# A change to a kernel

A Trainium2 kernel in raw Bass. Each change is traced through the code before it is run; then its result is given, and at the end why.

## The inputs

From the reference program:

~~~python
D_MODEL = 1024
BATCH = 1
SEQ = 512
DEPTH = 2
EXPAND = 2
D_INNER = EXPAND * D_MODEL
N_MEM = 256
EPS = 1e-6
NEG = -1e30
BIG = 1e30
POOL_WINDOWS = (2, 4, 8, 16)
POOL_WIDTH = 3 * D_INNER // 8
POOL_GROUP = POOL_WIDTH // len(POOL_WINDOWS)
RET_HEADS = 4
RET_DK = 128
RET_DV = 192
RET_CHUNK = 128
ROPE_BASE = 10000.0
MEM_HEADS = 4
MEM_DH = 128
MEM_WIDTH = MEM_HEADS * MEM_DH
NSA_HEADS = 12
NSA_KV = 2
NSA_HPG = NSA_HEADS // NSA_KV
NSA_DH = 128
CMP_BLOCK = 32
CMP_STRIDE = 16
CMP_HIDDEN = 256
SLC_BLOCK = 64
SLC_TOPK = 8
WINDOW = 512
NSA_QBLOCK = 32
REL_BUCKETS = 32
REL_MAX_DIST = 128
EVEN_SPLITS = (POOL_WIDTH, RET_HEADS * RET_DK, RET_HEADS * RET_DK, RET_HEADS * RET_DV, MEM_WIDTH, D_INNER)
ODD_SPLITS = (NSA_HEADS * NSA_DH,) + (NSA_KV * NSA_DH,) * 6 + (3 * NSA_HEADS, MEM_WIDTH, D_INNER)
EVEN_COLS = sum(EVEN_SPLITS)
ODD_COLS = sum(ODD_SPLITS)
DEPTH_2 = 1
FOURIER_WIDTH = D_MODEL // 2
FOURIER_GROUPS = 4
SSM_WIDTH = D_MODEL // 2
SSM_GROUP_CH = 16
def setup_inputs(seed=0):
    out = dict(first_inputs(seed))
    for name, value in second_inputs(seed + 1).items():
        if name != "x":
            out[name + "_2"] = value
    return out
def setup_inputs(seed=0):
    import zlib
    import numpy as np
    out = dict(_drawn_inputs(seed))
    spreads = {}
    factors = {'mem_norm_g': 5.456,
     'od_cmp_pe': 2.803,
     'od_cmp_b1': 46.024,
     'mix_norm_g_2': 2.912,
     'ssm_A_re_2': 64.0,
     'router_group_b_2': 15.666,
     'router_expert_b_2': 20.141,
     'final_norm_g_2': 8.107,
     'ssm_B_re_2': 2.764,
     'ssm_B_im_2': 2.688,
     'ssm_C_re_2': 2.878,
     'ssm_C_im_2': 2.97,
     'ffn_norm_g_2': 4.013}
    for name, (base, spread) in spreads.items():
        noise = np.random.default_rng([zlib.crc32(name.encode()), seed]).standard_normal(out[name].shape)
        drawn = base * np.exp(spread * noise) if base else spread * noise
        out[name] = __import__('jax').numpy.asarray(drawn.astype(out[name].dtype))
    for name, factor in factors.items():
        out[name] = (out[name] * factor).astype(out[name].dtype)
    return out
~~~

## The kernel

This version passes the check below. Parts that the changes do not touch are left out, as marked.

~~~python
from contextlib import ExitStack, contextmanager
import numpy as np
import concourse.bass as bass
from concourse import mybir
ALU = mybir.AluOpType
ACT = mybir.ActivationFunctionType
AX_X = mybir.AxisListType.X
F32 = mybir.dt.float32
F32R = mybir.dt.float32r
I32 = mybir.dt.int32
U32 = mybir.dt.uint32
P = 128
S = 512
NT = S // P
D = 1024
KD = D // P
# ... lines 17 to 23 left out
MH, MDH, N_MEM = 4, 128, 256
MT = N_MEM // P
D_IN = 2048
KI = D_IN // P
NH, NKV, DH = 12, 2, 128
HPG = NH // NKV
NCMP = 31
CMP_HID = 256
NBUCKET = 32
FW, FG = 512, 4
SG, SC, SN = 32, 16, 64
GP = SG // 2
L = 8
NCH = S // L
EG, EPG, NE = 8, 8, 64
DE = 512
KE = DE // P
# ... lines 41 to 44 left out
SLOT = 4096
RING, NRING = 0, 3
# ... lines 47 to 50 left out
Z0 = U0 + 8192
C0 = Z0 + 17408
N0 = C0 + 2520
TOTAL = N0 + SLOT
ROUTE = Z0 + 16640
def shape_constants():
# ... lines 57 to 71 left out
    for w in WINDOWS:
        cur = ((t >= s) & (t - s < w)).astype(np.float64)
        first = cur / np.minimum(t + 1, w) - (s == t)
# ... lines 75 to 102 left out
def view(k, off, *shape):
    n = int(np.prod(shape))
    ap = [t[:, off - lo:off - lo + n] for lo, hi, t in k.mem if lo <= off and off + n <= hi][0]
    if len(shape) == 2:
        return ap.rearrange("p (a b) -> p a b", a=shape[0])
    if len(shape) == 3:
        return ap.rearrange("p (a b c) -> p a b c", a=shape[0], b=shape[1])
    if len(shape) == 4:
        return ap.rearrange("p (a b c d) -> p a b c d", a=shape[0], b=shape[1], c=shape[2])
    return ap
# ... lines 113 to 124 left out
class Counter:
    def __init__(self, sem):
        self.sem, self.n = sem, 0
# ... lines 128 to 131 left out
class Kernel:
    def __init__(self, nc, ctx, dram, out):
# ... lines 134 to 136 left out
        base = nc.sbuf_base - 4 * TOTAL
        self.u_parts = nc.alloc_sbuf_tensor_at("u_parts", [P, 2 * KD * S], F32R, offset=base + 4 * U0).ap().rearrange(
            "p (i k s) -> p i k s", i=2, k=KD)
# ... lines 140 to 145 left out
        self.slot_table = nc.alloc_sbuf_tensor_at("slot_table", [P, 2 * NT * NE], F32R, offset=base + 4 * (C0 + 1792)
                                                  ).ap().rearrange("p (i m e) -> p i m e", i=2, m=NT)
        self.picks = nc.alloc_sbuf_tensor_at("picks", [P, NT * FOUR * SLOTS], F32R, offset=base + 4 * (Z0 + 10240)
                                             ).ap().rearrange("p (m e s) -> p m e s", m=NT, e=FOUR)
        self.picks0 = nc.alloc_sbuf_tensor_at("picks0", [P, NT * 512], F32R, offset=base + 4 * (Z0 + 14336)
# ... lines 151 to 156 stand in the diff
        self.ps = ctx.enter_context(nc.psum_tensor("ps", [P, 8, 512], F32))
        self.phase_sems, self.old_sems, self.now_open = [], [], None
        self.w_loaded = [self.lasting_sem(f"w_loaded{i}") for i in range(NRING)]
        self.chunk_used = self.lasting_sem("chunk_used")
# ... lines 161 to 164 left out
        self.g_mem = gains[:, 2 * KD:3 * KD]
# ... lines 166 to 168 left out
    def lasting_sem(self, name):
        return self.ctx.enter_context(self.nc.semaphore(name))
    def sem(self, name):
        s = self.nc.alloc_semaphore(name)
        self.phase_sems.append(s)
        return s
# ... lines 175 to 190 left out
    def link(self, eng, ins, which=None):
        c = which or self.dve_step
# ... lines 193 to 207 stand in the diff
    for c in range(2):
        cols("mix_out", d["w_out_2"][0], 512 * c, 512)
    return w
PHASES = ["mem_in", "even_in", "even_mix", "even_out", "odd_in", "nsa", "odd_out", "mix_in", "ssm", "mix_mid",
          "mix_out"]
SPLIT_PHASES = ("even_in", "even_out", "odd_in", "odd_out", "mix_in")
HALF = KD // 2
# ... lines 215 to 217 left out
EVEN_IN = column_blocks(("za", 0, 768, 384, False), ("rq", 768, 512, 512, False), ("rk", 1280, 512, 512, False),
# ... lines 219 to 225 left out
def load_weights(k, eng, phase, upto=None):
    at = PHASES.index(phase)
    while k.next_chunk < (len(k.chunks) if upto is None else upto):
        n = k.next_chunk
        use = PHASES.index(k.chunks[n][0])
        if (n >= NRING and PHASES.index(k.chunks[n - NRING][0]) > at
                or any(at <= PHASES.index(x) < use for x in SPLIT_PHASES)):
# ... lines 233 to 239 stand in the diff
def first_chunk(k, phase):
    return [i for i, c in enumerate(k.chunks) if c[0] == phase][0]
def wait_chunk(k, eng, n):
    eng.wait_ge(k.w_loaded[n % NRING], 16 * (n // NRING + 1))
class Group:
    def __init__(self, i, n, what, col, width, turned, t, last, done, evac, place):
        self.i, self.n, self.what, self.col, self.width, self.turned, self.t = i, n, what, col, width, turned, t
        self.last, self.done, self.evac, self.place = last, done, evac, place
        self.bank = i % 8
def plan(table, first, row_tiles, on_act):
    groups, done, place = [], 0, {"act": 0, "dve": 0}
    base_col = {}
    for c, (what, lo, n, turned) in enumerate(table):
        base_col.setdefault(what, lo)
        tiles = n // P if turned else row_tiles
        for t in range(tiles):
            last = t == tiles - 1
            done += 0 if last else 1
            eng = "act" if what in on_act else "dve"
            place[eng] += 1
            groups.append(Group(len(groups), first + c, what, lo - base_col[what], n, turned, t, last, done, eng,
                                place[eng]))
    return groups
class Projection:
    def __init__(self, k, name, table, first, row_tiles, on_act, uT, n_tok):
        self.k, self.uT, self.n_tok = k, uT, n_tok
        self.groups = plan(table, first, row_tiles, on_act)
        self.group_done = k.sem(name + "_group_done")
        self.emptied = {"act": k.sem(name + "_emptied_by_act"), "dve": k.sem(name + "_emptied_by_dve")}
    def tensor(self, pe, between=None):
        k = self.k
        for g in self.groups:
            if between:
                between(g.i)
            if g.t == 0:
                wait_chunk(k, pe, g.n)
            if g.i >= 8:
                old = self.groups[g.i - 8]
                pe.wait_ge(self.emptied[old.evac], old.place)
            w = view(k, k.slot(g.n), KD, g.width)
            for kk in range(KD):
                if g.turned:
                    mm = pe.matmul(k.ps[:, g.bank, 0:self.n_tok], w[:, kk, g.t * P:(g.t + 1) * P],
                                   self.uT[:, kk, :], start=kk == 0, stop=kk == KD - 1)
                else:
                    mm = pe.matmul(k.ps[:, g.bank, 0:g.width], self.uT[:, kk, g.t * P:(g.t + 1) * P],
                                   w[:, kk, :], start=kk == 0, stop=kk == KD - 1)
            mm.then_inc(k.chunk_used if g.last else self.group_done, 1)
    def wait_group(self, eng, g):
        if g.last:
            eng.wait_ge(self.k.chunk_used, g.n + 1)
        else:
            eng.wait_ge(self.group_done, g.done)
class SplitGroup:
    def __init__(self, i, n, block, part, ends, what, col, width, turned, t, evac, place):
        self.i, self.n, self.block, self.part, self.ends = i, n, block, part, ends
# ... lines 296 to 313 stand in the diff
        if by_tile:
            self.groups.sort(key=lambda g: (g.block, g.t, g.part) if g.block == 0 else (g.block, g.part, g.t))
            for i, g in enumerate(self.groups):
                g.i = i
        self.upto = [1 + max(g.i for g in self.groups if g.n == n) for n in range(len(self.table))]
        self.loaded = [k.sem(f"{name}_piece_loaded{i}") for i in range(2)]
        self.high, self.low = k.sem(name + "_high_ready"), k.sem(name + "_low_ready")
        self.group_done = k.sem(name + "_group_done")
        self.emptied = {"act": k.sem(name + "_emptied_by_act"), "dve": k.sem(name + "_emptied_by_dve")}
    def raw(self, n):
        w = self.table[n][2]
        o = KD * PIECE * (n % 2)
        return self.k.w_raw[:, o:o + HALF * w].rearrange("p (k n) -> p k n", k=HALF)
    def part(self, n, i):
        w, o = self.table[n][2], KD * PIECE * (2 * ((n + self.flip) % 2) + i)
# ... lines 329 to 336 stand in the diff
                sp.wait_ge(self.after.low, len(self.after.table) - 1 + n)
            self.begin(sp, n)
    def scalar_split(self, act, n):
        if n < len(self.table):
            act.wait_ge(self.loaded[n % 2], 16 * (n // 2 + 1))
            if n >= 2:
                act.wait_ge(self.group_done, self.upto[n - 2])
            elif self.after:
                act.wait_ge(self.after.group_done, self.after.upto[n - 2])
            act.copy(self.part(n, 0), self.raw(n)).then_inc(self.high, 1)
    def vector_split(self, dve, n):
        if n < len(self.table):
# ... lines 349 to 354 stand in the diff
        for g in self.groups:
            if g.t == 0 and g.part == 0 and left:
                left(g.block - 1)
            if g.t == 0 and g.part and guest:
                for bank in range(4 * ((g.block + 1) % 2), 4 * ((g.block + 1) % 2) + 4):
                    if bank in in_bank:
                        pe.wait_ge(self.emptied[in_bank[bank].evac], in_bank[bank].place)
# ... lines 362 to 366 left out
            if g.part == 0 and g.bank in in_bank:
                old = in_bank[g.bank]
# ... lines 369 to 376 stand in the diff
                    pe.wait_ge(columns.low, ku + 1)
                for x, y in ((0, 0), (0, 1), (1, 0)):
                    first, last = ku == 0 and x + y == 0, ku == KD - 1 and x == 1
# ... lines 380 to 383 left out
            mm.then_inc(self.group_done, 1)
            if columns and g.n == 0:
                columns.turn_column(pe, HALF + g.t)
    def wait_group(self, eng, g):
        eng.wait_ge(self.group_done, g.i + 1)
class Norm:
    def __init__(self, k, name, src, T, uT=None, gT=None, scratch=None, stat=0, prior=None, dst=None):
        self.k, self.src, self.T, self.uT, self.gT, self.scratch = k, src, T, uT, gT, scratch
        self.dst = src if dst is None else dst
# ... lines 393 to 397 left out
        self.normed, self.turned, self.ready = k.sem(name + "_normed"), k.sem(name + "_turned"), k.sem(name + "_uT")
        self.low = k.sem(name + "_low_ready")
# ... lines 400 to 423 left out
        for kk in range(KD):
# ... lines 425 to 434 left out
    def turned_to(self, kk):
        if self.T == MT:
            return self.k.ps[:, kk // 2, 256 * (kk % 2):256 * (kk % 2) + 256]
        return self.k.ps[:, kk, :]
    def scalar_high(self, act, ks):
        for kk in ks:
            act.wait_ge(self.turned, kk + 1)
            act.activation(self.k.u_parts[:, 0, kk, :], self.k.ps[:, kk, :], ACT.Copy,
                           scale=self.gT[:, kk:kk + 1]).then_inc(self.ready, 1)
    def vector_low(self, dve, ks):
        for kk in ks:
            dve.wait_ge(self.ready, kk + 1)
            dve.scalar_tensor_tensor(out=self.k.u_parts[:, 1, kk, :], in0=self.k.ps[:, kk, :],
                                     scalar=self.gT[:, kk:kk + 1], in1=self.k.u_parts[:, 0, kk, :].bitcast(F32),
                                     op0=ALU.mult, op1=ALU.subtract).then_inc(self.low, 1)
# ... lines 450 to 457 stand in the diff
        self.h = view(k, H0, NT, D)
        self.squares = view(k, Y0, D)
# ... lines 460 to 467 left out
    def sync(self, sp):
        for g, row in zip(self.gains, self.rows):
            sp.dma_start(g, row.to_broadcast([P, D])).then_inc(self.g_in, 16)
# ... lines 471 to 484 left out
    def scalar_high(self, act, t):
        for j in range(2):
            act.wait_ge(self.turned, 2 * t + j + 1)
            act.copy(self.k.u_parts[:, 0, 4 * j:4 * j + 4, t * P:(t + 1) * P], self.bank(t, j)).then_inc(self.high, 1)
# ... lines 489 to 530 left out
    def vector_low(self, dve, t):
        for j in range(2):
            dve.wait_ge(self.high, 2 * t + j + 1)
            dst = [self.k.u_parts[:, i, 4 * j:4 * j + 4, t * P:(t + 1) * P] for i in range(2)]
# ... lines 535 to 571 left out
    def tensor(self, pe, t, part):
        if part == 0 and t == 0:
            self.turn(pe, t)
        if part == (1 if self.double else 0) and t + 1 < NT:
            self.turn(pe, t + 1)
        if part == 0:
            pe.wait_ge(self.low, 2 * (t + 1))
# ... lines 579 to 588 left out
class Prep:
    def __init__(self, k):
# ... lines 591 to 594 left out
        self.raw, self.ldt = view(k, U0 + 4096, 3, P), view(k, U0 + 4480, 2)
# ... lines 596 to 608 left out
def cmul(k, eng, o_re, o_im, a_re, a_im, b_re, b_im, tmp, step=None):
# ... lines 610 to 615 left out
MEM_KV_E = [("mk_e", 0, 512, True), ("mv_e", 512, 512, False)]
MEM_KV_O = [("mk_o", 0, 512, True), ("mv_o", 512, 512, False)]
# ... lines 618 to 624 stand in the diff
    k.mv = [view(k, Z0 + 10240, MT, 512), view(k, Z0 + 12288, MT, 512)]
    const_loaded, ident_loaded, gain_loaded = (k.sem(n) for n in ("const_loaded", "ident_loaded", "gain_loaded"))
    pp = Prep(k)
    table, hot, tab = view(k, Y0 + 2048, NH), view(k, Y0 + 2064, 2048), view(k, Y0 + 4112, 2048)
    bias_in, masked, t_done, t_out = (k.sem("bias_" + n) for n in ("loaded", "mask_row", "biased", "negated"))
# ... lines 630 to 640 stand in the diff
        @block.sync
        def _(sp):
            mem_r = d["mem"][0].rearrange("(m p) n -> p m n", p=P)
            x_r = d["x"][0].rearrange("(m p) n -> p m n", p=P)
            for m in range(MT):
                sp.dma_start(mem_nat[:, m, :], mem_r[:, m, :]).then_inc(mem_loaded[m], 16)
            sp.dma_start(k.ident, d["ident"]).then_inc(ident_loaded, 16)
            q = 2 * GP
            sp.dma_start(pp.raw[0:q, 0, :], d["ssm_A_re_2"][0].rearrange("d (q a) n -> (d q) (a n)", a=2)).then_inc(pp.raw_in, 16)
            sp.dma_start(pp.raw[0:q, 1, :], d["ssm_A_im_2"][0].rearrange("d (q a) n -> (d q) (a n)", a=2)).then_inc(pp.raw_in, 16)
            sp.dma_start(pp.ldt[0:q, :], d["ssm_log_dt_2"][0].rearrange("d (q a) -> (d q) a", a=2)).then_inc(pp.raw_in, 16)
            with nc.allow_non_contiguous_dma(reason="a norm's gains, one per partition"):
# ... lines 653 to 659 stand in the diff
                for dr in range(2):
                    for twice in range(2):
                        sp.dma_start(pp.Cn[:, 2 * i + dr, :, twice, :],
                                     d[n][0, dr].rearrange("(t g) c n -> (g c) t n", t=4)).then_inc(pp.c_in, 16)
            for i, n in enumerate(("ssm_B_re_2", "ssm_B_im_2")):
# ... lines 665 to 675 stand in the diff
            sp.dma_start(k.e_dram, view(k, Z0 + 1024, 4096)).then_inc(pp.stored, 16)
# ... lines 677 to 684 left out
        def _(pe):
# ... lines 686 to 695 left out
            for c in range(4):
                mm = pe.matmul(k.ps[0:NH, 4 + c, :], table[0:NBUCKET + 1, :], hot[0:NBUCKET + 1, 512 * c:512 * c + 512],
# ... lines 698 to 718 stand in the diff
            norm_m.scalar_root(act)
# ... lines 720 to 726 stand in the diff
                               k.ps[0:NH, 4 + 2 * c:6 + 2 * c, :], ACT.Copy, scale=-1.0).then_inc(t_out, 1)
            act.wait_ge(norm_m.squared, MT)
            act.wait_ge(pp.ang_ok, 1)
# ... lines 730 to 745 stand in the diff
                k.link(dve, dve.tensor_scalar(o, i, s1, s2, op0, op1) if op1 else dve.tensor_scalar(o, i, s1, None, op0))
            def tt(o, a, b, op):
                k.link(dve, dve.tensor_tensor(o, a, b, op))
            def empty(groups):
                for g in groups:
                    kv.wait_group(dve, g)
                    dst = k.mk[g.what == "mk_o"]
                    dve.tensor_copy(dst[:, g.t, :], k.ps[:, g.bank, 0:N_MEM]).then_inc(kv.emptied["dve"], 1)
# ... lines 754 to 767 stand in the diff
            dve.wait_ge(pp.raw_in, 48)
            dve.tensor_copy(pp.raw[0:2 * GP, 2, :].rearrange("p (a n) -> p a n", a=2),
                            spread(pp.ldt[0:2 * GP, :], 2, SN)).then_inc(pp.spread, 1)
            norm_m.vector_mean(dve)
            norm_m.vector_scale(dve)
# ... lines 773 to 778 stand in the diff
            ts(r["n"], r["th"], 1.0 / (TWO_PI_HI + TWO_PI_LO), ROUND, ALU.mult, ALU.add)
            ts(r["n"], r["n"], ROUND, None, ALU.subtract)
# ... lines 781 to 815 left out
            src = (cos, sin)
            for i in range(3):
                dst = (pp.zz[:, 2 * (i % 2), :], pp.zz[:, 2 * (i % 2) + 1, :])
                cmul(k, dve, *dst, *src, *src, pp.tmp32)
                src = dst
# ... lines 821 to 836 left out
            cmul(k, dve, pp.Bb[:, 0, :, :], pp.Bb[:, 1, :, :], pp.Br[:, 0, :, :], pp.Br[:, 1, :, :],
                 spread(r["c_re"], 2, SC), spread(r["c_im"], 2, SC), pp.tmpB)
# ... lines 839 to 844 stand in the diff
    za = view(k, H0, NT, POOL_W)
# ... lines 846 to 862 left out
    with k.block() as block:
# ... lines 864 to 875 left out
        def _(sp):
            sp.dma_start(view(k, Z0 + 14336, 1024), d["rot"]).then_inc(rot_loaded, 16)
            pr.sync(sp, 2)
        @block.tensor
        def _(pe):
            for kk in range(HALF):
                turn.turn_column(pe, kk)
            def guest(block, bank):
# ... lines 884 to 893 left out
            def left(block):
                if 1 <= block <= 4:
                    pe.wait_ge(w_out, 4 * block)
# ... lines 897 to 922 left out
        def _(dve):
# ... lines 924 to 927 left out
            for g in pr.groups:
# ... lines 929 to 950 left out
                else:
                    dst = za if g.what == "za" else rv
                    ins = dve.tensor_copy(dst[:, g.t, g.col:g.col + g.width], bank)
                ins.then_inc(pr.emptied["dve"], 1)
class MemAttention:
    def __init__(self, k, name, layer, xqT, scratch, stat, turn_banks=(2, 3), mix_banks=(4, 5)):
        self.k, self.mk, self.mv, self.xqT = k, k.mk[layer], k.mv[layer], xqT
        self.turn_banks, self.mix_banks = turn_banks, mix_banks
        self.p = view(k, scratch, 3, N_MEM)
        self.pT = view(k, scratch + 3 * N_MEM, 2, MT, P)
        self.st = view(k, stat, 4, 4)
        self.y = view(k, Y0, NT, D_IN)
        self.scored, self.low, self.exped, self.turned, self.copied, self.mixed, self.stored = (
            k.sem(f"{name}_{n}") for n in ("scored", "low", "exped", "turned", "copied", "mixed", "stored"))
        self.steps = [(h, t) for h in range(MH) for t in range(NT)]
# ... lines 966 to 969 left out
    def tensor(self, pe, guest=None):
# ... lines 971 to 999 left out
    def scalar(self, act, guest=None):
# ... lines 1001 to 1012 left out
    def vector(self, dve, guest=None):
# ... lines 1014 to 1037 left out
def even_mix(k):
# ... lines 1039 to 1050 left out
    mv = view(k, k.misc + 1456, 2, NT, 2)
# ... lines 1052 to 1055 left out
    decay_in, turned, copied_a, copied_v, scored, decayed, mixed, ln_in, ln_root, ln_taken, ln_inverse = (
        k.sem("ret_" + n) for n in ("decay", "turned", "copied_act", "copied_dve", "scored", "decayed", "mixed",
                                    "moments", "root", "centred", "inverse"))
# ... lines 1059 to 1066 left out
    with k.block() as block:
        @block.sync
        def _(sp):
            sp.dma_start(view(k, U0 + 4096, 2048), d["decay"]).then_inc(decay_in, 16)
            sp.dma_start(view(k, Z0 + 13312, 1536), d["band"]).then_inc(band_in, 16)
            sp.dma_start(pool_w[0:PH], d["ev_pool_w"][0].rearrange("g (h c) n -> c g h n", h=2)).then_inc(pool_w_in, 16)
            sp.dma_start(pscale, d["ev_pool_scale"].to_broadcast([P, POOL_W])).then_inc(pscale_in, 16)
            load_weights(k, sp, "even_mix")
            for n in range(2):
                ahead.begin(sp, n)
        @block.tensor
        def _(pe):
            for i in range(2 * RH):
                src = rq if i % 2 == 0 else rk
# ... lines 1081 to 1236 left out
def out_projection(k, name, h_dram, spill, gains, loaded_ahead, split_ahead, table=False):
    nc = k.nc
    y = view(k, Y0, NT, D_IN)
    parts = (k.u_parts, k.u_parts2)
    h = view(k, H0, NT, D)
    turned, high, low, loaded, added, spilled = (
        k.sem(f"{name}_{n}") for n in ("turned", "y_high", "y_low", "h_loaded", "added", "spilled"))
# ... lines 1244 to 1249 left out
    if table:
        k.next_pr = SplitProjection(k, "mix", MIX_IN, k.d["w_in_2"][0], ("gate",), after=pr,
                                    by_tile=True)
# ... lines 1253 to 1256 left out
        def _(sp):
            pr.sync(sp, loaded_ahead)
            sp.wait_ge(turned, KI)
            tail.sync(sp)
        @block.gpsimd
        def _(pool):
            pool.dma_start(h, h_dram.rearrange("(m p) n -> p m n", p=P)).then_inc(loaded, 16)
            if table:
                read_out_table(k, pool, tab_in, tab_step)
            if spill is not None:
                pool.wait_ge(added, NT * D // 512)
                pool.dma_start(spill.rearrange("(m p) n -> p m n", p=P), h).then_inc(spilled, 16)
# ... lines 1269 to 1334 left out
        rows = k.d["od_w_in"][0].rearrange("(k p) n -> p k n", p=P)
        self.src = [rows[:, :, lo:lo + LATE_W] for _, lo, _ in ODD_LATE]
        self.units = [(j, what, turned, t) for j, (what, _, turned) in enumerate(ODD_LATE)
                      for t in range(LATE_W // P if turned else NT)]
        self.upto = [sum(u[0] <= j for u in self.units) for j in range(len(ODD_LATE))]
        self.loaded = [k.sem(f"late_piece_loaded{i}") for i in range(2)]
        self.high, self.low, self.done, self.emptied = (
            k.sem("late_" + n) for n in ("high_ready", "low_ready", "done", "emptied"))
    def raw(self, j):
        o = KD * PIECE * (j % 2)
        return self.k.w_raw[:, o:o + KD * LATE_W].rearrange("p (k n) -> p k n", k=KD)
    def part(self, j, i):
        o = KD * PIECE * (2 * (j % 2) + i)
        return self.k.w_parts[:, o:o + KD * LATE_W].rearrange("p (k n) -> p k n", k=KD)
    def sync(self, sp):
        for j, src in enumerate(self.src):
            if j < 2:
                sp.wait_ge(self.pr.low, len(self.pr.table) - 1 + j)
            else:
                sp.wait_ge(self.low, j - 1)
            sp.dma_start(self.raw(j), src).then_inc(self.loaded[j % 2], 16)
    def scalar_split(self, act, j):
        act.wait_ge(self.loaded[j % 2], 16 * (j // 2 + 1))
        if j < 2:
            act.wait_ge(self.pr.group_done, self.pr.upto[j - 2])
        else:
            act.wait_ge(self.done, self.upto[j - 2])
        act.copy(self.part(j, 0), self.raw(j)).then_inc(self.high, 1)
# ... lines 1363 to 1367 left out
        j, _, turned, _ = self.units[i]
# ... lines 1369 to 1390 left out
        j, what, _, t = self.units[i]
        act.wait_ge(self.done, i + 1)
        act.copy({"ks": k.ksT, "kw": k.kwT, "vs": k.vs}[what][:, t, :], self.bank(i)).then_inc(self.emptied, 1)
def odd_in(k):
# ... lines 1395 to 1408 left out
    raw, w2 = view(k, k.misc, CMP_HID), view(k, k.misc + 256, 2, 2, DH)
# ... lines 1410 to 1416 left out
    WIDE = NKV * (NCMP + 1) - 1
    ROUNDS, FIRST = 4, 2
    PER = 32 // ROUNDS
    TURN, LAST = FIRST + ROUNDS, FIRST + ROUNDS + 1
    tokens = [slice(64 * kv, 64 * kv + WIDE) for kv in range(2)]
# ... lines 1422 to 1424 left out
        def _(sp):
            sp.dma_start(pe_nat[0:64, :], d["od_cmp_pe"][0].rearrange("a l d -> (a l) d")).then_inc(small, 16)
            sp.dma_start(from31, d["from31"]).then_inc(small, 16)
            pr.sync(sp)
            late.sync(sp)
# ... lines 1430 to 1484 left out
            def left(block):
                if block == 0:
                    pe.wait_ge(posed_out, 1)
                elif FIRST <= block < TURN:
                    pe.wait_ge(sum_out, block - FIRST + 1)
                elif block == TURN:
                    pe.wait_ge(hid_out, 4)
                elif block == LAST:
                    pe.wait_ge(k_out, 1 + NKV)
# ... lines 1494 to 1570 left out
def nsa(k):
# ... lines 1572 to 1574 left out
    WIDE = 8 * (NT - 1) + NCMP
# ... lines 1576 to 1598 left out
    scored, low, exped, turned, cop_a, cop_v, mixed, stored = (
        k.sem("nsa_" + x) for x in ("scored", "low", "exped", "turned", "copied_act", "copied_dve", "mixed", "stored"))
# ... lines 1601 to 1634 left out
        def _(pool):
            pool.wait_ge(k.cmp_summed, k.cmp_rounds)
            pool.memset(blocks, 0.0).then_inc(c_cleared, 1)
# ... lines 1638 to 1793 left out
            def guest(u):
                if u == late.upto[0] * 2 + 1:
                    late.vector_split(dve, 2)
                if 4 <= u < 4 + NT:
                    shift(u - 4)
                if 6 <= u < 6 + NT:
                    scale(u - 6)
# ... lines 1801 to 1861 left out
        def _(sp):
            pr.sync(sp)
# ... lines 1864 to 1899 left out
            def left(block):
                if 1 <= block <= 4:
                    pe.wait_ge(kk_ok, block)
            pr.tensor(pe, guest, left, lambda t, part: tail.tensor(pe, t, part))
        @block.scalar
        def _(act):
            for g in pr.groups:
                if g.t == 0 and g.n:
                    pr.scalar_split(act, g.n + 1)
                if g.ends and g.evac == "act":
                    pr.wait_group(act, g)
                    act.activation(y[:, g.t, g.col:g.col + g.width], k.ps[:, g.bank, 0:g.width],
                                   ACT.Sigmoid).then_inc(pr.emptied["act"], 1)
# ... lines 1913 to 1939 left out
def ssm(k):
    nc, d = k.nc, k.d
    first = first_chunk(k, "mix_mid")
# ... lines 1943 to 1949 left out
    T = view(k, lent, SG, P)
    FA = view(k, U0 + 4096, NT, 2, FG, P)
    waves, dft = view(k, k.slot(first + 1) + 2048, NT, S), view(k, k.misc + 2080, 2 * P)
    CS = view(k, spare + 2048, FG, S)
# ... lines 1954 to 1976 left out
        def _(pool):
            for b in range(4):
                pool.tensor_copy(u2g[0:NCH, 8 * b:8 * b + 8, :, :],
                                 u2[0:NCH, :, 8 * b:8 * b + 8, :].rearrange("p j g c -> p g j c")).then_inc(u_by_g, 1)
# ... lines 1981 to 2114 left out
    def __init__(self, k, first):
        self.k, self.first = k, first
        self.raw = [view(k, k.slot(first + n), KD, 512) for n in range(2)]
        self.parts = [(rounded(k, f"out_w{n}_high", o, KD, 512), rounded(k, f"out_w{n}_low", k.slot(first + n), KD, 512))
                      for n, o in enumerate((Z0, RING + SLOT))]
        self.high, self.low = ([k.lasting_sem(f"out_w{n}_{what}") for n in range(2)] for what in ("high", "low"))
# ... lines 2121 to 2138 left out
    first = first_chunk(k, "mix_mid")
    raw = [view(k, k.slot(first + i), 4, n) for i, n in enumerate((D, 512, D))]
# ... lines 2141 to 2155 left out
        def _(sp):
            sp.dma_start(ys, k.ys_dram.rearrange("(m p) n -> p m n", p=P)).then_inc(ys_in, 16)
            load_weights(k, sp, "mix_mid")
# ... lines 2159 to 2300 left out
    shape = (KD, DE) if n % 6 < 4 else (2, 2, D)
# ... lines 2302 to 2305 left out
    sem, _ = part_sem(k, n)
# ... lines 2307 to 2318 left out
    sem, count = part_sem(k, n)
# ... lines 2320 to 2340 left out
    before = view(k, R0 + 744, P)
# ... lines 2342 to 2352 left out
    first = first_chunk(k, "mix_out")
# ... lines 2354 to 2356 left out
     ex_in, ex_out, m_ok, r_mm, c_mm, done, hn_high, hn_low, w_gained, iota_ok, zeros_set, lg_in, picked0, gathered0, taken0) = (
# ... lines 2358 to 2398 left out
        def _(pool):
            pool.memset(ones, 1.0).then_inc(done, 1)
            pool.memset(k.zeros[0:1].bitcast(F32), 0.0).then_inc(zeros_set, 1)
            for m in range(NT):
                pool.wait_ge(added, NT + m + 1)
                pool.dma_start(k.x3_dram[P * m:P * (m + 1), :], h[:, m, :]).then_inc(k.x3_stored, 16)
# ... lines 2405 to 2659 left out
    nc, ps = k.nc, k.ps
# ... lines 2661 to 2676 left out
    last = Finish(k, MoreBlocks(k, y_done, rows_ready, stored))
# ... lines 2678 to 2691 left out
        def _(pool):
            for e in range(n_pairs):
                if e % 2 == 0:
                    pool.wait_ge(placed, e // 2 + 1)
                pool.wait_ge(rows_ready, 2 * e + 2)
                pool.indirect_dma_start(k.y_dram, bass.IndirectOffsetOnAxis(ap=k.slot_row[:, e:e + 1].bitcast(U32), axis=0),
                                        yn[:, e % STORES, :], None, bounds_check=2 * S - 1, oob_is_err=False
                                        ).then_inc(stored[e % STORES], 16)
            last.gpsimd(pool)
# ... lines 2701 to 2864 left out
        self.table = view(k, t, 16, NE)
        self.prod = view(k, t + 1024, 16, NE)
        self.ids, self.base, self.upto = (view(k, t + 2048 + 16 * i, 16) for i in range(3))
        self.ends = view(k, t + 2112, NE)
# ... lines 2869 to 2875 left out
        self.place = k.picks[:, 0, 1, 0:2 * NT].rearrange("p (i m) -> p i m", i=2)
# ... lines 2877 to 2914 left out
        k, ps, table, prod, ids, base, upto = self.k, self.k.ps, self.table, self.prod, self.ids, self.base, self.upto
# ... lines 2916 to 2956 left out
        k, ps, homes, xT, aT, yT = self.k, self.k.ps, self.homes, self.xT, self.aT, self.yT
# ... lines 2958 to 2993 left out
        k, ps, yn = self.k, self.k.ps, self.yn
# ... lines 2995 to 3018 left out
        self.gain, self.squares = view(k, U0 + SLOT, D), view(k, U0 + SLOT + D, D)
        self.rows = [view(k, RING + SLOT, NT, D), view(k, RING + 2 * SLOT, NT, D)]
# ... lines 3021 to 3091 left out
        for name, rows, n in (("keep", P, 2208), ("ct", P, 1024), ("e", P, 4096), ("w1", P, 8192), ("kk", SC, 7680)):
# ... lines 3093 to 3119 left out
def kernel(**inputs):
# ... lines 3121 to 3128 left out
    for name, a in held.items():
        arrays[f"in_{name}"] = a
        dram[name] = nc.dram_tensor(f"in_{name}", a.shape, _mybir.dt.from_np(a.dtype), kind="ExternalInput").ap()
# ... lines 3132 to 3135 left out
~~~

## The check

Each version is built for the chip and then run in the instruction-level simulator with its race detector on. The run must end, and the outputs must be finite and agree with the reference within bounds. A version can fail by a data race, a semaphore race, a deadlock, NaN or inf, wrong values, a read of memory that it has not written, or a refusal by the build. The simulator fills memory that was never written with NaN and refuses most reads of bytes that still belong to an earlier tile. The race detector takes semaphore waits and drains, with what follows from them, as order. Queue order serves between TensorE's matmuls and transposes, except in the row-tile case below; on another engine it does not order a compute instruction's write after an earlier compute instruction's read, whatever the distance. It also counts as data races, when nothing orders them, two engines on one PSUM bank and 32-partition quadrant, reads included; two matmuls from different row tiles of one tiling mode into one bank and quadrant; and two Pool instructions in which different Q7 cores both read or both write the same 16 partitions, the cores being counted from each operand's start partition. A wait on an engine's compute instruction covers its earlier compute instructions. Most reads of SBUF or PSUM bytes last written under another tensor's name are refused, padding included.

## Change 1, to the kernel above

~~~diff
--- before.py
+++ after.py
@@ -151,6 +151,8 @@
                                               ).ap().rearrange("p (m x) -> p m x", m=NT)[:, :, 0:FOUR * SLOTS].rearrange(
                                                   "p m (e s) -> p m e s", e=FOUR)
         self.zeros = nc.alloc_sbuf_tensor_at("zeros", [P, 512], F32R, offset=base + 4 * (C0 + 1280)).ap()
+        self.m_parts = nc.alloc_sbuf_tensor_at("m_parts", [P, 2 * KD * N_MEM], F32R, offset=base + 4 * N0).ap().rearrange(
+            "p (i k s) -> p i k s", i=2, k=KD)
         self.w_raw = nc.alloc_sbuf_tensor_at("w_raw", [P, 2 * KD * PIECE], F32, offset=base + 4 * RING).ap()
         gains = nc.alloc_sbuf_tensor_at("gains", [P, 4 * KD], F32, offset=base + 4 * (C0 + P)).ap()
         self.base = base
@@ -193,15 +195,12 @@
         c.inc(ins)
         eng.wait_ge(c.sem, c.n)
     def slot(self, n):
-        return RING + (1 if n == 3 else (n + (n >= 4)) % NRING) * SLOT
+        return RING + (n + 2) % NRING * SLOT
 def weight_chunks(k):
     d = k.d
     w = []
     def cols(phase, src, lo, n):
         w.append((phase, src.rearrange("(k p) n -> p k n", p=P)[:, :, lo:lo + n]))
-    for layer in (d["ev_w_mem_kv"][0], d["od_w_mem_kv"][0]):
-        for c in range(2):
-            cols("mem_in", layer, 512 * c, 512)
     w.append(("mix_mid", d["w_fourier_out_2"][0].rearrange("(k p) n -> p k n", p=P)))
     w.append(("mix_mid", d["ssm_w_glu_2"][0].rearrange("(k p) n -> p k n", p=P)))
     w.append(("mix_mid", d["w_ssm_out_2"][0].rearrange("(k p) n -> p k n", p=P)))
@@ -233,7 +232,7 @@
             return
         src = k.chunks[n][1]
         if n >= NRING:
-            eng.wait_ge(k.chunk_used, {3: 2, 5: 4}.get(n, n - NRING + 1))
+            eng.wait_ge(k.chunk_used, n - NRING + 1)
         a, b = src.shape[1], src.shape[2]
         eng.dma_start(view(k, k.slot(n), a, b), src).then_inc(k.w_loaded[n % NRING], 16)
         k.next_chunk += 1
@@ -296,18 +295,20 @@
         self.what, self.col, self.width, self.turned, self.t = what, col, width, turned, t
         self.evac, self.place, self.bank = evac, place, 4 * (block % 2) + t
 class SplitProjection:
-    def __init__(self, k, name, table, src, on_act=(), after=None, flip=0, by_tile=False):
+    def __init__(self, k, name, table, src, on_act=(), after=None, flip=0, by_tile=False, u=None, tiles=NT):
         self.k, self.after, self.flip = k, after, flip
-        rows = src.rearrange("(h k p) n -> h p k n", k=HALF, p=P)
-        self.parts = rows.shape[0]
+        self.u, self.tokens = k.u_parts if u is None else u, tiles * P
+        srcs = src if isinstance(src, list) else [src] * len(table)
+        rows = [x.rearrange("(h k p) n -> h p k n", k=HALF, p=P) for x in srcs]
+        self.parts = rows[0].shape[0]
         self.table = [b for b in table for _ in range(self.parts)]
-        self.src = [rows[n % self.parts, :, :, lo:lo + w] for n, (_, lo, w, _) in enumerate(self.table)]
+        self.src = [rows[n // self.parts][n % self.parts, :, :, lo:lo + w] for n, (_, lo, w, _) in enumerate(self.table)]
         self.groups, place, base_col = [], {"act": 0, "dve": 0}, {}
         for n, (what, lo, w, turned) in enumerate(self.table):
             base_col.setdefault(what, lo)
             eng = "act" if what in on_act else "dve"
             ends = n % self.parts == self.parts - 1
-            for t in range(w // P if turned else NT):
+            for t in range(w // P if turned else tiles):
                 place[eng] += 1 if ends else 0
                 self.groups.append(SplitGroup(len(self.groups), n, n // self.parts, n % self.parts, ends, what,
                                               lo - base_col[what], w, turned, t, eng, place[eng]))
@@ -329,8 +330,8 @@
         return self.k.w_parts[:, o:o + HALF * w].rearrange("p (k n) -> p k n", k=HALF)
     def begin(self, sp, n):
         sp.dma_start(self.raw(n), self.src[n]).then_inc(self.loaded[n % 2], 16)
-    def sync(self, sp, begun=0):
-        for n in range(begun, len(self.table)):
+    def sync(self, sp, begun=0, upto=None):
+        for n in range(begun, len(self.table) if upto is None else upto):
             if n >= 2:
                 sp.wait_ge(self.low, n - 1)
             elif self.after:
@@ -349,6 +350,10 @@
             dve.wait_ge(self.high, n + 1)
             dve.tensor_tensor(self.part(n, 1), self.raw(n), self.part(n, 0).bitcast(F32),
                               ALU.subtract).then_inc(self.low, 1)
+    def pool_split(self, pool, n):
+        pool.wait_ge(self.high, n + 1)
+        pool.tensor_tensor(self.part(n, 1), self.raw(n), self.part(n, 0).bitcast(F32), ALU.subtract
+                           ).then_inc(self.low, 1)
     def tensor(self, pe, guest=None, left=None, arrive=None, columns=None):
         k = self.k
         in_bank = {}
@@ -369,8 +374,8 @@
                 pe.wait_ge(self.emptied[old.evac], old.place)
             if g.ends:
                 in_bank[g.bank] = g
-            out = k.ps[:, g.bank, 0:S if g.turned else g.width]
-            w, u = [self.part(g.n, i) for i in range(2)], k.u_parts
+            out = k.ps[:, g.bank, 0:self.tokens if g.turned else g.width]
+            w, u = [self.part(g.n, i) for i in range(2)], self.u
             for kk in range(HALF):
                 ku = HALF * g.part + kk
                 if columns and g.block == 0 and g.t == 0:
@@ -450,8 +455,14 @@
     def scalar_out(self, act):
         for kk in range(KD):
             act.wait_ge(self.turned, (kk | 1) + 1)
-            act.activation(self.uT[:, kk, :], self.turned_to(kk), ACT.Copy,
+            act.activation(self.uT[:, 0, kk, :], self.turned_to(kk), ACT.Copy,
                            scale=self.gT[:, kk:kk + 1]).then_inc(self.ready, 1)
+    def vector_out_low(self, dve):
+        for kk in range(KD):
+            dve.wait_ge(self.ready, kk + 1)
+            dve.scalar_tensor_tensor(out=self.uT[:, 1, kk, :], in0=self.turned_to(kk), scalar=self.gT[:, kk:kk + 1],
+                                     in1=self.uT[:, 0, kk, :].bitcast(F32), op0=ALU.mult, op1=ALU.subtract
+                                     ).then_inc(self.low, 1)
 class TileNorm:
     def __init__(self, k, name, gains, added, first_pr):
         self.k, self.rows, self.added, self.first_pr = k, gains, added, first_pr
@@ -618,7 +629,6 @@
 def mem_in(k):
     nc, d = k.nc, k.d
     mem_nat = view(k, Y0, MT, D)
-    memT = view(k, Z0 + 14336, KD, N_MEM)
     x_nat = view(k, H0, NT, D)
     squares = view(k, Z0, D)
     k.mk = [view(k, Z0 + 9216, MH, N_MEM), view(k, Z0 + 11264, MH, N_MEM)]
@@ -630,11 +640,13 @@
     k.bias_stored = k.lasting_sem("bias_stored")
     mem_loaded = [k.sem(f"mem_loaded{m}") for m in range(MT)]
     x_loaded = [k.sem(f"x_loaded{m}") for m in range(NT)]
-    norm_m = Norm(k, "norm_mem", mem_nat, MT, memT, k.g_mem, squares, 0)
+    norm_m = Norm(k, "norm_mem", mem_nat, MT, k.m_parts, k.g_mem, squares, 0)
     norm_x = Norm(k, "norm_even", x_nat, NT, scratch=squares, stat=8)
-    kv = Projection(k, "mem_kv", MEM_KV_E + MEM_KV_O, 0, MT, ("mv_e", "mv_o"), memT, N_MEM)
+    kv = SplitProjection(k, "mem_kv", MEM_KV_E + MEM_KV_O, [d["ev_w_mem_kv"][0]] * 2 + [d["od_w_mem_kv"][0]] * 2,
+                         ("mv_e", "mv_o"), flip=1, u=k.m_parts, tiles=MT)
+    C_BANKS = (6, 7, 4, 5)
     here = len(k.phase_sems)
-    k.even_pr = ahead = SplitProjection(k, "even", EVEN_IN, d["ev_w_in"][0], ("gate",), flip=1)
+    k.even_pr = ahead = SplitProjection(k, "even", EVEN_IN, d["ev_w_in"][0], ("gate",), after=kv, flip=1)
     k.even_sems = k.phase_sems[here:]
     del k.phase_sems[here:]
     with k.block() as block:
@@ -653,7 +665,8 @@
                 sp.dma_start(k.g_mem, d["mem_norm_g"].rearrange("(k p) -> p k", p=P)).then_inc(gain_loaded, 16)
             sp.dma_start(table[0:NBUCKET, :], d["rel_bias"]).then_inc(bias_in, 16)
             sp.dma_start(hot[0:NBUCKET + 1, :], d["hot"]).then_inc(bias_in, 16)
-            load_weights(k, sp, "mem_in", 2)
+            for n in range(2):
+                kv.begin(sp, n)
             for m in range(NT):
                 sp.dma_start(x_nat[:, m, :], x_r[:, m, :]).then_inc(x_loaded[m], 16)
             for i, n in enumerate(("ssm_C_re_2", "ssm_C_im_2")):
@@ -665,11 +678,8 @@
                 sp.dma_start(pp.Br[:, i, :, :], d[n][0].rearrange("d (q a) n c -> (a n) (d q) c", a=2)).then_inc(pp.c_in, 16)
             with nc.allow_non_contiguous_dma(reason="the first norm's gains, one per partition"):
                 sp.dma_start(k.g_even, d["norm_g"][0].rearrange("(k p) -> p k", p=P)).then_inc(const_loaded, 16)
-            load_weights(k, sp, "mem_in", 3)
-            sp.wait_ge(k.chunk_used, 1)
-            for n in range(2):
-                ahead.begin(sp, n)
-            load_weights(k, sp, "mem_in")
+            kv.sync(sp, 2)
+            ahead.sync(sp, 0, 2)
             sp.wait_ge(t_out, 2)
             sp.dma_start(k.bias_dram, tab[0:NH, :]).then_inc(k.bias_stored, 16)
             sp.wait_ge(pp.e_ok, 1)
@@ -698,21 +708,21 @@
                                start=True, stop=True)
                 if c % 2:
                     mm.then_inc(t_done, 1)
-            pe.wait_ge(norm_m.ready, KD)
-            def between(i):
-                if i == 4:
-                    pe.wait_ge(t_out, 2)
-                if i == 6:
-                    pe.wait_ge(kv.emptied["dve"], 3)
+            pe.wait_ge(norm_m.low, KD)
+            def guest(block, bank):
+                if block == 2:
                     pe.wait_ge(pp.c_in, 16 * 10)
                     for c in range(4):
                         for t4 in range(4):
-                            t = pe.transpose(k.ps[:, (7, 0, 1, 2)[c], P * t4:P * (t4 + 1)],
+                            t = pe.transpose(k.ps[:, C_BANKS[c], P * t4:P * (t4 + 1)],
                                              pp.Cn[:, c, t4, :, :].rearrange("p a n -> p (a n)"), k.ident)
                         t.then_inc(pp.c_T, 1)
-                if i == 7:
+            def left(block):
+                if block == 0:
+                    pe.wait_ge(t_out, 2)
+                if block == 2:
                     pe.wait_ge(pp.c_out, 4)
-            kv.tensor(pe, between)
+            kv.tensor(pe, guest, left)
         @block.scalar
         def _(act):
             norm_m.scalar_sums(act, mem_loaded)
@@ -720,7 +730,9 @@
             act.wait_ge(pp.taken, 1)
             act.activation(pp.prm[:, 2, :], pp.prm[:, 2, :], ACT.Exp).then_inc(pp.dt_ok, 1)
             act.wait_ge(gain_loaded, 16)
+            kv.scalar_split(act, 0)
             norm_m.scalar_out(act)
+            kv.scalar_split(act, 1)
             for c in range(2):
                 act.wait_ge(t_done, c + 1)
                 act.activation(tab[0:NH, 1024 * c:1024 * c + 1024].rearrange("p (c n) -> p c n", c=2),
@@ -730,16 +742,22 @@
             act.activation(pp.prm[:, 8, :], pp.prm[:, 9, :], ACT.Exp).then_inc(pp.trig_ok, 1)
             act.activation(pp.prm[:, 7, :], pp.prm[:, 10, :], ACT.Sin).then_inc(pp.trig_ok, 1)
             act.activation(pp.prm[:, 12, :], pp.prm[:, 11, :], ACT.Sin).then_inc(pp.trig_ok, 1)
+            kv.scalar_split(act, 2)
             norm_x.scalar_sums(act, x_loaded)
             norm_x.scalar_root(act)
-            for g in kv.groups:
-                if g.evac == "act":
-                    if g.n == 3 and g.t == 0:
-                        act.wait_ge(k.chunk_used, 3)
-                        ahead.scalar_split(act, 0)
-                    kv.wait_group(act, g)
-                    dst = k.mv[g.what == "mv_o"]
-                    act.activation(dst[:, g.t, :], k.ps[:, g.bank, :], ACT.Copy).then_inc(kv.emptied["act"], 1)
+            kv.scalar_split(act, 3)
+            def empty(what):
+                for g in kv.groups:
+                    if g.ends and g.what == what:
+                        kv.wait_group(act, g)
+                        dst = k.mv[g.what == "mv_o"]
+                        act.activation(dst[:, g.t, :], k.ps[:, g.bank, :], ACT.Copy).then_inc(kv.emptied["act"], 1)
+            kv.scalar_split(act, 4)
+            empty("mv_e")
+            for n in range(5, 8):
+                kv.scalar_split(act, n)
+            ahead.scalar_split(act, 0)
+            empty("mv_o")
         @block.vector
         def _(dve):
             def ts(o, i, s1, s2, op0, op1=None):
@@ -754,14 +772,14 @@
             def take_read_out():
                 for i in range(4):
                     dve.wait_ge(pp.c_T, i + 1)
-                    by_half = k.ps[:, (7, 0, 1, 2)[i], :].rearrange("p (q a c) -> p q a c", a=2, c=SC)
+                    by_half = k.ps[:, C_BANKS[i], :].rearrange("p (q a c) -> p q a c", a=2, c=SC)
                     for a in range(2):
                         half = slice(SN * a, SN * (a + 1))
                         ins = dve.tensor_scalar(pp.CT[half, i // 2, GP * (i % 2):GP * (i % 2 + 1), :], by_half[half, :, a, :],
                                                 (1.0, -1.0)[i // 2], None, ALU.mult)
                     ins.then_inc(pp.c_out, 1)
             dve.memset(table[NBUCKET:NBUCKET + 1, :], -BIG).then_inc(masked, 1)
-            mine = [g for g in kv.groups if g.evac == "dve"]
+            mine = [g for g in kv.groups if g.evac == "dve" and g.ends]
             r = {n: pp.prm[:, i, :] for i, n in enumerate(
                 ("A_re", "A_im", "dt", "a_re", "a_im", "c_re", "c_im", "sin", "mod", "x", "th", "half", "s2", "n",
                  "t", "inv"))}
@@ -773,6 +791,7 @@
             dve.wait_ge(pp.turned, 1)
             dve.tensor_copy(pp.prm[:, 0:3, :], k.ps[:, 7, 256:352].rearrange("p (i q) -> p i q", i=3)).then_inc(pp.taken, 1)
             dve.wait_ge(pp.taken, 1)
+            norm_m.vector_out_low(dve)
             dve.wait_ge(pp.dt_ok, 1)
             for o, i in (("x", "A_re"), ("th", "A_im")):
                 tt(r[o], r[i], r["dt"], ALU.mult)
@@ -839,6 +858,11 @@
             dve.sem_inc(pp.kept, 1)
             empty(mine[MH:])
             ahead.vector_split(dve, 0)
+        @block.gpsimd
+        def _(pool):
+            for n in range(len(kv.table)):
+                kv.pool_split(pool, n)
+    ahead.after = None
 def even_in(k):
     nc, d = k.nc, k.d
     x_nat = view(k, H0, NT, D)
~~~

### Trace

1. Hunks in order.
 - `m_parts`: new F32R tensor at N0, 2*8*256 = 4096 words per partition.
 - `slot`, `weight_chunks`: the four mem_in chunks go; slots become `(n + 2) % NRING`.
 - `load_weights`: the exceptions 3 and 5 go.
 - `SplitProjection`: gains a list of sources, `u`, `tiles`, `sync(upto)`, `pool_split`, and an output width `self.tokens`.
 - `Norm`: `scalar_out` writes `uT[:, 0, kk, :]`; the new `vector_out_low` writes `uT[:, 1, kk, :]` on VectorE and increments `low`.
 - `mem_in`: `memT` goes; `kv` becomes a `SplitProjection`; the read-out transposes use `C_BANKS = (6, 7, 4, 5)`; the waits in PE, ACT, DVE and SP are rearranged; a Pool program is added; `ahead.after = None`.

2. Space for `m_parts`. It starts at N0, and `TOTAL = N0 + SLOT` with SLOT = 4096 words. 4096 words end exactly at TOTAL, so no space is added. Both halves are written under the name `m_parts` (`scalar_out`, `vector_out_low`) before PE reads them behind `pe.wait_ge(norm_m.low, KD)`. Whether anything else lives at N0 in mem_in stands in lines left out.

3. Slots. The first mix_mid chunk was n = 4, slot (4+1)%3 = 2; then 0, 1. Now n = 0 gives 2, then 0, 1: the same places. The mix_out chunks were 7 and 8 (slots 2, 0) and are now 3 and 4 (slots 2, 0). Is reuse guarded? n = 3 waits `chunk_used` for 1 and n = 4 for 2, the mix_mid chunks in those slots. Chunks 0 to 2 have no `chunk_used` wait, but `at <= PHASES.index(x) < use` keeps them back until after mix_in. The order holds for the printed loads.

4. Sources and groups of `kv`. The table has 4 entries and 2 parts, hence 8 pieces. `rows[n // self.parts][n % self.parts, ...]` uses source indices 0,0,1,1,2,2,3,3, right for two even and two odd entries. Groups: n=0 is i 0-3, n=1 is 4-7, n=2 is 8-9, n=3 is 10-11, n=4 is 12-15, n=5 is 16-19, n=6 is 20-21, n=7 is 22-23. `upto` = 4, 8, 10, 12, 16, 20, 22, 24. Banks are 0-3 for mk and 4-5 for mv. The turned output is 256 wide by `self.tokens`, which matches `0:N_MEM` in `empty`.

5. Piece buffers. A raw half for n = 2 is refilled after `sp.wait_ge(self.low, n - 1)`, low 1; Pool's subtraction of piece 0 follows ACT's copy through `high`, so both readers are finished. ACT's overwrite of parts at n = 2 waits `group_done` 4; at n = 7 it waits 20. Pool's write follows ACT's `high`. The `ahead` pieces wait `kv.low` 7 and 8, and `ahead.scalar_split(act, 0)` waits `kv.group_done` 22. Its part index (0+1)%2 = 1 is that of kv piece 6, whose last group is number 21 and brings `group_done` to 22. Those orders are sound. Pool works on SBUF only, on all 128 partitions.

6. The normalised memory in PSUM. `turned_to` for T == MT returns `ps[:, kk // 2, 256 * (kk % 2):...]`. So kk 0 and 1 share bank 0, 2 and 3 bank 1, 4 and 5 bank 2, 6 and 7 bank 3. ACT reads these in `scalar_out`, and now DVE reads them too. Does anything keep ACT and DVE apart on one bank?
 - ACT, kk = 0: `act.wait_ge(self.turned, (kk | 1) + 1)`, turned 2, reads bank 0 columns 0-255, `ready` becomes 1.
 - ACT, kk = 1: turned 2 again, already met; reads bank 0 columns 256-511, `ready` becomes 2.
 - DVE, kk = 0: `dve.wait_ge(self.ready, kk + 1)`, ready 1; `in0=self.turned_to(kk)` reads bank 0 columns 0-255.
 The DVE read at kk = 0 is released by the first activation alone. ACT's second activation waits on PE's `turned` only. No edge runs from DVE's read to it, nor from it to DVE's read.

7. Could an earlier wait close that pair? `(kk | 1) + 1` holds ACT until PE has written both halves of a bank, so it separates PE from ACT. It does not make `ready` cover the pair. On the DVE side the preceding wait is `pp.taken`, before `vector_out_low`; on ACT the preceding items are `gain_loaded` and `kv.scalar_split(act, 0)`. None orders ACT kk = 1 against DVE kk = 0. The middle trip kk = 4 repeats it: DVE needs ready 5, ACT at kk = 5 needs turned 6, both on bank 2. At kk = 6 it recurs on bank 3. For odd kk, `ready` covers both activations of the bank, so those four reads are ordered.

8. Is read against read counted? The check says two engines on one PSUM bank and quadrant, reads included. The Trainium skill's PSUM page says a ScalarE read beside a VectorE read of one bank and quadrant raises a collision even at disjoint columns. The operands span all 128 partitions, hence all quadrants. The four-tile `vector_low` differs: there bank kk is a separate bank per kk, so the same `ready` wait is enough.

9. Read-out banks. `guest` at block 2, part 1 waits for emptied banks 4 and 5 (act place 2), then transposes into 6, 7, 4, 5. Banks 4-7 held the bias rows; `left(0)` waits `t_out` 2 beforehand, which covers ACT's reads. `left(2)` waits `pp.c_out` 4 before block 3 writes banks 4 and 5. Bank 7's earlier use by `pp` is read before `taken`; PE's wait for that lies in left-out lines. Nothing new is open in the printed waits.

10. Deadlock. ACT splits 0 and 1 need only loads. Split 2 needs groups 0-3, which need `norm_m.low` 8 and `kv.low` 1; DVE reaches `vector_out_low` ahead of `dt_ok`, and Pool follows `high`. Split 3 needs 8 groups, split 4 needs 10, and `empty("mv_e")` needs 12, which depends on splits 2 and 3 only. Block 2 needs DVE's first four emptyings and ACT's two; split 7 needs 20. No cycle shows, although parts of DVE's order are left out.

11. Weighing. The projection, ring renumbering and piece handshakes hold as far as printed. The defect is the new DVE reads in `vector_out_low`: kk = 0 on bank 0 has no order with ACT's kk = 1 on the same bank, on every schedule. It comes early in the first phase, and DVE would be sitting at the `ready` wait as ACT moves to kk = 1, so overlap in time is likely as well. The forecast is a data race reported as a PSUM bank conflict between ScalarE and VectorE.

Verdict before the run: it fails with a data race (chance of passing: 5 in 100).

### Result

The version failed with a data race.

~~~text
PsumBankConflict: PSUM bank conflict (core 0): DVE READ(ps) and the earlier Activation READ(ps) both use PSUM bank 0, partitions 0-31, and nothing orders them: the earlier instruction is Activation instruction #7 and engine DVE is only synchronized with Activation instructions through #6.
Prior Instruction I-497 : ACT Activation wait:S[norm_mem_turned]>=2 out=[dt.float32r@m_parts_57_set+256:[[4096, 128], [1, 256]]] in=[dt.float32@ps_set+256:[[4096, 128], [1, 256]], 0, dt.float32@gains_59_set+17:[[32, 128], [1, 1]], 0] func=ActivationFunctionType.Copy  update:S[norm_mem_uT]++1
Current Instruction I-579 : DVE TensorScalarPtr wait:S[norm_mem_uT]>=1 out=[dt.float32r@m_parts_57_set+2048:[[4096, 128], [1, 256]]] in=[dt.float32@ps_set:[[4096, 128], [1, 256]], dt.float32@gains_59_set+16:[[32, 128], [1, 1]], dt.float32@m_parts_57_set:[[4096, 128], [1, 256]]] op0=AluOpType.mult reverse0=False op1=AluOpType.subtract reverse1=False apply_transpose=False is_tensor_scalar_addr=False is_scalar_tensor_tensor=True is_tensor_tensor_scan=False negate_second_output=False  update:S[norm_mem_low_ready]++1
~~~

## Trying a fix

Steps 6 to 8 found this. The Activation read at `ps_set+256`, instruction #7, is the second activation (kk = 1) on bank 0; DVE's read at `ps_set` waits only for `norm_mem_uT` 1, through #6. The wait in `vector_out_low` has to cover both activations of a bank.

~~~diff
--- before.py
+++ after.py
@@ -460,5 +460,5 @@
     def vector_out_low(self, dve):
         for kk in range(KD):
-            dve.wait_ge(self.ready, kk + 1)
+            dve.wait_ge(self.ready, (kk | 1) + 1)
             dve.scalar_tensor_tensor(out=self.uT[:, 1, kk, :], in0=self.turned_to(kk), scalar=self.gT[:, kk:kk + 1],
                                      in1=self.uT[:, 0, kk, :].bitcast(F32), op0=ALU.mult, op1=ALU.subtract
~~~

DVE now waits for `ready` 2, 4, 6 and 8, so both ACT reads of a bank precede both DVE reads, on all four banks. ACT makes the eight increments without waiting for `low`, so no cycle arises, and the largest count is still KD. No space changes. What remains is a second fault behind the first, in the left-out order of the vector program or in what else uses the words at N0; the printed handshakes look sound. Chance of passing: 80 in 100.

The patched version passed the check.

The run confirms that waiting for both activations of a bank removes the conflict, and that no second fault shows in the simulator; the patched version was not run on a chip. The patch cures the fault. It gives up only the overlap of DVE's even-kk read with ACT's odd-kk activation on the same bank, which is the conflict itself. The printed code shows no other place to mend: `Norm.vector_low` has one bank per kk.

## Why change 1 failed

The rule goes by bank and quadrant, reads included, so disjoint columns do not help. It stands in the check and in the Trainium skill's PSUM page. Before the change DVE did not read the normalised memory in these banks, and `(kk | 1) + 1` kept ACT off a bank that PE was still writing. By the skill page, overlapping ScalarE and VectorE reads raise `PSUM_COLLISION` and mostly return wrong data, so a chip is exposed whenever the two overlap.

The trace in hindsight. The forecast was right. Step 6 decided it, with steps 7 and 8 supplying the missing edge and the rule.

Step 10 is false in "which depends on splits 2 and 3 only": `group_done` reaches 12 only after groups 0 to 11, so it needs splits 0 to 3, their Pool low parts, `left(0)`'s `t_out` 2 and, by PE's waits on banks 0-3 at block 1, part 1, DVE's first four emptyings. ACT's share of these comes before `empty("mv_e")` in its order, Pool only follows `high`, and the patched version ran to the end, so the conclusion of no cycle stands.

Steps 2, 9 and 10 left points to unprinted lines. The patched version keeps the `m_parts`, ring, piece and read-out changes and passed, which settles those doubts for the simulator only.

To carry over. When a change adds a second engine's access to PSUM tiles that share a bank, check that each access by the other engine to the same bank and 32-partition quadrant is ordered before it or after it, not just the access to the same columns; disjoint columns and read-only access do not help.
